# A change to a kernel

A Trainium2 kernel in raw Bass. Each change is traced through the code before it is run; then its result is given, and at the end why.

## The inputs

From the reference program:

~~~python
D_MODEL = 1024
BATCH = 1
SEQ = 256
DEPTH = 2
GMLP_GROUPS = 8
GMLP_GROUP_DIM = 64
GMLP_WIDTH = GMLP_GROUPS * GMLP_GROUP_DIM
CHUNK = 128
MLA_HEADS = 8
QK_NOPE_DIM = 64
QK_ROPE_DIM = 32
V_HEAD_DIM = 64
Q_LORA_RANK = 384
KV_LORA_RANK = 256
QK_HEAD_DIM = QK_NOPE_DIM + QK_ROPE_DIM
MLA_WIDTH = MLA_HEADS * V_HEAD_DIM
ROPE_THETA = 10000.0
Q_BLOCK = 128
IN_SPLITS = (
    GMLP_WIDTH,
    2 * GMLP_WIDTH,
    2 * GMLP_WIDTH + Q_LORA_RANK,
    2 * GMLP_WIDTH + Q_LORA_RANK + KV_LORA_RANK,
    2 * GMLP_WIDTH + Q_LORA_RANK + KV_LORA_RANK + QK_ROPE_DIM,
    2 * GMLP_WIDTH + Q_LORA_RANK + KV_LORA_RANK + QK_ROPE_DIM + D_MODEL,
)
IN_TOTAL = 2 * GMLP_WIDTH + Q_LORA_RANK + KV_LORA_RANK + QK_ROPE_DIM + 2 * D_MODEL
DENSE_FF = 2752
N_EXPERTS = 8
TOP_K = 2
EXPERT_FF = 3584
MOE_BLOCK = 128
N_DENSE = (DEPTH + 1) // 2
N_MOE = DEPTH // 2
EPS = 1e-6
kernel_name = "hybrid_gmlp_mla_moe_block"
_drawn_inputs = setup_inputs
def setup_inputs(seed: int = 0) -> dict:
    key = jax.random.key(seed)
    ks = iter(jax.random.split(key, 32))
    L, D = DEPTH, D_MODEL
    def nrm(shape, scale):
        return jax.random.normal(next(ks), shape, jnp.float32) * scale
    return {
        "x": nrm((BATCH, SEQ, D), 1.0),
        "c": nrm((BATCH, D), 1.0),
        "positions": jnp.broadcast_to(jnp.arange(SEQ, dtype=jnp.int32)[None, :], (BATCH, SEQ)),
        "ada_w": nrm((L, D, 6 * D), D ** -0.5),
        "ada_b": nrm((L, 6 * D), 0.02),
        "norm_mix_pre": 1.0 + nrm((L, D), 0.05),
        "norm_mix_post": 1.0 + nrm((L, D), 0.05),
        "norm_ffn_pre": 1.0 + nrm((L, D), 0.05),
        "norm_ffn_post": 1.0 + nrm((L, D), 0.05),
        "w_in": nrm((L, D, IN_TOTAL), D ** -0.5),
        "gmlp_ln_g": 1.0 + nrm((L, GMLP_WIDTH), 0.05),
        "gmlp_ln_b": nrm((L, GMLP_WIDTH), 0.02),
        "gmlp_ws": nrm((L, GMLP_GROUPS, CHUNK, CHUNK), CHUNK ** -0.5),
        "gmlp_bs": 1.0 + nrm((L, GMLP_GROUPS, CHUNK), 0.02),
        "mla_q_norm": 1.0 + nrm((L, Q_LORA_RANK), 0.05),
        "mla_w_uq": nrm((L, Q_LORA_RANK, MLA_HEADS * QK_HEAD_DIM), Q_LORA_RANK ** -0.5),
        "mla_kv_norm": 1.0 + nrm((L, KV_LORA_RANK), 0.05),
        "mla_w_ukv": nrm((L, KV_LORA_RANK, MLA_HEADS * (QK_NOPE_DIM + V_HEAD_DIM)), KV_LORA_RANK ** -0.5),
        "w_branch_a": nrm((L, GMLP_WIDTH, D), GMLP_WIDTH ** -0.5),
        "w_branch_b": nrm((L, MLA_WIDTH, D), MLA_WIDTH ** -0.5),
        "w_out": nrm((L, D, D), D ** -0.5),
        "ffn_w_gate": nrm((N_DENSE, D, DENSE_FF), D ** -0.5),
        "ffn_w_up": nrm((N_DENSE, D, DENSE_FF), D ** -0.5),
        "ffn_w_down": nrm((N_DENSE, DENSE_FF, D), DENSE_FF ** -0.5),
        "moe_router": nrm((N_MOE, D, N_EXPERTS), D ** -0.5),
        "moe_router_bias": nrm((N_MOE, N_EXPERTS), 0.01),
        "moe_w1": nrm((N_MOE, N_EXPERTS, D, EXPERT_FF), D ** -0.5),
        "moe_w3": nrm((N_MOE, N_EXPERTS, D, EXPERT_FF), D ** -0.5),
        "moe_w2": nrm((N_MOE, N_EXPERTS, EXPERT_FF, D), EXPERT_FF ** -0.5),
    }
def setup_inputs(seed=0):
    import zlib
    import numpy as np
    out = dict(_drawn_inputs(seed))
    spreads = {}
    factors = {'mla_q_norm': 5.888, 'gmlp_ln_b': 2.67}
    for name, (base, spread) in spreads.items():
        noise = np.random.default_rng([zlib.crc32(name.encode()), seed]).standard_normal(out[name].shape)
        drawn = base * np.exp(spread * noise) if base else spread * noise
        out[name] = __import__('jax').numpy.asarray(drawn.astype(out[name].dtype))
    for name, factor in factors.items():
        out[name] = (out[name] * factor).astype(out[name].dtype)
    return out
~~~

## The kernel

This version passes the check below. Parts that the changes do not touch are left out, as marked.

~~~python
import itertools
from contextlib import ExitStack
import numpy as np
import concourse.bass as bass
from concourse import mybir
P = 128
D = 1024
SEQ = 256
T = SEQ // P
K = D // P
L = 2
GROUPS, GDIM = 8, 64
GW = GROUPS * GDIM
HEADS, NOPE, ROPE, VD = 8, 64, 32, 64
QKD = NOPE + ROPE
QR, KVR = 384, 256
# ... lines 17 to 29 left out
EXPERTS = 8
# ... lines 31 to 35 left out
CH = 2048
NRAW, NHIGH = 9, 5
# ... lines 38 to 43 left out
PLACES = ONCE_AT + 2
RETURN = 52
PER_ITEM = 6 * NG
PAIRED = 58
LAST_PAIR = EXPERTS * PER_ITEM - 2
# ... lines 49 to 94 left out
        at = FF_SIZES[:j].count(w)
# ... lines 96 to 113 left out
        for a, (_, _, at) in enumerate(ADA_AT):
# ... lines 115 to 118 left out
STREAM = stream()
RAW_OF = {(kind, n, q): r for r, (kind, n, q) in enumerate(STREAM)}
NR = len(STREAM)
# ... lines 122 to 124 left out
def raw_ring():
    out, free, fills, last = [], [(0, slot) for slot in range(NRAW)], [0] * PLACES, [None] * PLACES
    def fill(slot, r, by):
        out.append((slot, fills[by], last[slot], by))
        last[slot] = r
# ... lines 130 to 141 left out
    at = {slot: n for n, slot in free}
    pairs = [(max(at[a], at[b]), a, b) for a, b in PAIRS]
    for c in range(PAIRED, ITEMS * PER_ITEM, 2):
        pairs = sorted(p for p in pairs if not (p[1] > NRAW and c >= LEAVE or p[2] == NRAW and c >= EXPERTS * PER_ITEM))
        _, a, b = pairs.pop(0)
        pairs.append((NR + c + 1 + HELD, a, b))
        fills[a] += 1
        if c == LAST_PAIR:
            fills[b] += 1
        fill(a, NR + c, a)
        fill(b, NR + c + 1, b if c == LAST_PAIR else a)
    return out
RING = raw_ring()
LAST_IN = [max(r for r, place in enumerate(RING) if place[0] == slot) for slot in range(PLACES)]
def paired(c):
    return c >= PAIRED and c != LAST_PAIR
GATES = [(l, v) for l, v in ADA if v in (G_M, G_F)]
def spot(kind, g, half=1):
    if kind == "w2":
# ... lines 161 to 164 left out
def item_order():
    out = []
    for g in range(NG):
        out += [(spot(kind, g, 0), kind, g) for kind in ("w1", "w3")]
        if g:
            out.append((spot("w2", g - 1, 0), "w2", g - 1))
# ... lines 171 to 176 stand in the diff
UNITS_ALL = EXPERTS * NG
TINY = EXPERTS - 1
TINY_CAP = P // 4
# ... lines 180 to 186 stand in the diff
        small = n in SMALL_AT
        item, g = divmod(at[small], NG)
        out.append(((SMALL_ITEMS if small else LARGE_ITEMS)[item], g))
        at[small] += 1
# ... lines 191 to 195 left out
SMALL = [i in SMALL_ITEMS for i, _ in UNITS]
# ... lines 197 to 199 left out
PREP_OF = {i: p for p, i in enumerate(PREPS)}
# ... lines 201 to 204 left out
FINISHED = {i: f + 1 for f, i in enumerate(FINISH)}
FINISH_AT = {FINAL[i] + 2: i for i in FINISH}
CLEAR_AT = PREP_AT[END][1] + 1
ROWS_OUT = {}
for _n in range(UNITS_ALL):
    if _n in FINISH_AT:
        ROWS_OUT[FINISH_AT[_n]] = 16 * (len(ROWS_OUT) + 1)
    if _n == CLEAR_AT:
        ROWS_OUT[END] = 16 * (len(ROWS_OUT) + 1)
ALL_ROWS = max(ROWS_OUT.values())
# ... lines 215 to 218 left out
def unit_chunk(n, kind, half):
    if kind == "w2":
        n += 1
    return max(6 * n - 2, 0) + {"w1": 0, "w3": 2, "w2": 4 if n < UNITS_ALL else 0}[kind] + half
# ... lines 223 to 234 left out
CQ_BANK, KR_BANK, V_BANK, U_BANK = (0, 5), (1, 6), (2, 3), (4, 7)
# ... lines 236 to 245 left out
def build(nc, A, out):
    with ExitStack() as ctx:
        def sb(name, shape, dt=f32):
            return ctx.enter_context(nc.sbuf_tensor(name, shape, dt))
        def sem(name):
            return ctx.enter_context(nc.semaphore(name))
# ... lines 252 to 261 left out
        r4 = sb("r4", [P, 4 * 512])
        r57 = sb("r57", [P, CH])
        r5, r7 = r57[:, 0:D], r57[:, D:CH]
# ... lines 265 to 277 left out
        AB = sb("scale_shift", [P, 2 * L, 2, K])
        ident = sb("ident", [P, P])
        ones = sb("ones", [P, P])
        before = sb("before", [P, P])
# ... lines 282 to 286 left out
        ms, rstd = sb("mean_sq", [P, 4]), sb("rstd", [P, 4])
# ... lines 288 to 311 left out
        ps = ctx.enter_context(nc.psum_tensor("ps", [P, 8, 512], f32))
        y_sb = r2[:, :].rearrange("p (t d) -> p t d", t=T)
# ... lines 314 to 317 left out
        scratch = r3[:, 0:T * D].rearrange("p (t d) -> p t d", t=T)
# ... lines 319 to 326 left out
        S = r4[:, :].rearrange("p (u s) -> p u s", u=4)
# ... lines 328 to 332 left out
        y_exp = r6[:, 0:T * D].rearrange("p (t d) -> p t d", t=T)
# ... lines 334 to 337 left out
        gate_f = r7
# ... lines 339 to 393 left out
        def raw_of(r, e=CH):
            slot = RING[r][0]
            if slot >= ONCE_AT:
                return (r3, r57)[slot - ONCE_AT][:, 0:e]
            if slot == HIDDEN_AT:
                return b_whole[1].rearrange("p k s -> p (k s)")[:, 0:e]
            if slot >= TURNED_AT:
                return hT_raw[slot - TURNED_AT][:, 0:e]
            if slot >= HIGH_AT:
                return hi_raw[:, slot - HIGH_AT, 0:e]
            return raw[:, row_of(slot), 0:e] if slot <= NRAW else r6[:, (slot - NRAW - 1) * CH:(slot - NRAW - 1) * CH + e]
# ... lines 405 to 409 left out
        def wait_emptied(engine, r):
            if r >= NR:
                engine.wait_ge(used, NW + r - NR + 1)
# ... lines 413 to 422 left out
        def wait_full(engine, r):
            _, fill, _, by = RING[r]
            engine.wait_ge(raw_full[by], 16 * (fill + (NRAW <= by < ONCE_AT)))
# ... lines 426 to 434 left out
        def col(at, n=1):
# ... lines 436 to 442 left out
        raw_full = [sem(f"raw_full{i}") for i in range(NRAW)] + early_in + half_in + second_in[:1] + [sem(f"once_full{i}") for i in range(2)]
# ... lines 444 to 454 left out
        var_ready, rstd_ready = sem("var_ready"), sem("rstd_ready")
        sq_done, diag_ready, xt_full = (sem(n) for n in ("sq_done", "diag_ready", "xt_full"))
# ... lines 457 to 473 left out
        m_gt, m_gtc, m_silu, m_hb, m_t, m_hh, m_h = (sem(n) for n in ("m_gt", "m_gtc", "m_silu", "m_hb", "m_t", "m_hh", "m_h"))
        m_yc, m_sc, m_acc, m_y0 = sem("m_yc"), sem("m_sc"), sem("m_acc"), sem("m_y0")
        first_hot, idx_full, idx_ready = sem("first_hot"), sem("idx_full"), sem("idx_ready")
        xr_full, xr_act, xr_dve = sem("xr_full"), sem("xr_act"), sem("xr_dve")
        bw_ready, bw_full, ov_ready, hot0_ready, x0_act = (sem(n) for n in ("bw_ready", "bw_full", "ov_ready", "hot0_ready", "x0_act"))
# ... lines 479 to 485 stand in the diff
        o_done, out_done = sem("o_done"), sem("out_done")
        v_step, v_loop, v_rows = sem("v_step"), sem("v_loop"), sem("v_rows")
        p_step = sem("p_step")
        block = ctx.enter_context(nc.Block())
        @block.sync
        def _(sp):
            sp.dma_start(c_row, A["c"]).then_inc(c_in, 16)
            for t in range(T):
                sp.dma_start(x[:, t, :], A["x"][0, t * P:(t + 1) * P, :]).then_inc(x_in[t], 16)
            def slot_free(r):
                slot, _, before_, _ = RING[r]
                if before_ is not None:
                    wait_emptied(sp, before_)
                elif slot == NRAW:
                    sp.wait_ge(brT_full, T * L)
                elif slot == NRAW + 1 or slot >= ONCE_AT:
                    sp.wait_ge(o_full, T * L)
                elif slot == NRAW + 2:
                    sp.wait_ge(mt_full, 4 * L)
                elif slot == HIDDEN_AT:
                    sp.wait_ge(used, CHUNK["m1.ab3"] + 1)
                elif slot >= TURNED_AT:
                    sp.wait_ge(used, CHUNK["m1.wo3"] + 1)
                elif slot >= HIGH_AT:
                    sp.wait_ge(used, max(s for s in range(PLAIN, NW) if (s - PLAIN) % NHIGH == slot - HIGH_AT) + 1)
            def early_load(s):
                _, t, (a, b), _ = WEIGHTS[s]
                sp.dma_start(early[s], A[t][a, b]).then_inc(early_in[s], 16)
            def first_pair(kk, arrived):
                for s in range(2):
                    _, t, (a, b), e = WEIGHTS[s]
                    at = slice(kk * e // 2, (kk + 1) * e // 2)
                    sp.dma_start(early[s][:, at], A[t][a, b][:, at]).then_inc(arrived[s], 16)
            for r, (kind, n, q) in enumerate(STREAM):
                slot_free(r)
                if kind == "first" and q < 2:
                    sp.dma_start(raw_of(r)[:, 0:D], A["w_first"][q, :, 0:D]).then_inc(half_in[q], 16)
                    sp.dma_start(raw_of(r)[:, D:CH], A["w_first"][q, :, D:CH]).then_inc(raw_full[q], 16)
                    if q == 0:
                        sp.dma_start(cols[:, :], A["cols"]).then_inc(consts_in, 16)
                    first_pair(q, (early_in, second_in)[q])
                    continue
                if kind == "first":
                    src, e = A["w_first"][q], CH
                elif kind == "ada":
                    l, v = ADA[n]
                    src, e = A["w_ada"][l, v, q], CH
                else:
                    _, t, (a, b), e = WEIGHTS[n]
                    src = A[t][a, b]
                sp.dma_start(raw_of(r, e), src).then_inc(raw_full[RING[r][0]], 16)
                if kind == "first":
                    early_load(q)
            def moe_load(c, kind, e, g):
                src = A["moe_" + kind]
                src = src[e, g] if isinstance(e, int) else src[bass.ds(e, 1), g, :, :].rearrange("e p n -> p (e n)")
                if paired(c):
                    sp.wait_ge(used, NW + max(RING[NR + c + half][2] for half in range(2)) - NR + 1)
                    sp.dma_start(pair_of(NR + c), src).then_inc(raw_full[RING[NR + c][3]], 16)
                    return
# ... lines 546 to 552 stand in the diff
                    i, g = UNITS[n]
                    moe_load(unit_chunk(n, kind, 0), kind, expert[i], g)
            def item_loads(i, e):
                for c, kind, g in item_order() + LAST:
                    moe_load(i * PER_ITEM + c, kind, e, g)
            for n, (i, g) in enumerate(UNITS):
                if g == 0 and i:
                    sp.wait_ge(experts_ready, 1)
                    expert[i] = sp.value_load(info[0:1, i:i + 1], min_val=0, max_val=EXPERTS - 1)
                unit_loads(n, ("w1", "w3"))
                if n:
# ... lines 564 to 570 stand in the diff
            sp.wait_ge(route_ready, 1)
            spare = sp.value_load(info[0:1, ITEMS:ITEMS + 1], min_val=0, max_val=SPARE)
            store(0)
            with sp.If(spare > 0):
                for i in range(EXPERTS, ITEMS):
                    with sp.If(spare > i - EXPERTS):
                        item_loads(i, sp.value_load(info[0:1, i:i + 1], min_val=0, max_val=EXPERTS - 1))
                store(1)
                sp.wait_ge(out_done, 128)
            sp.wait_ge(out_done, 64)
        @block.gpsimd
        def _(pool):
# ... lines 583 to 590 left out
            def take_gate(g, dst, s):
                pool.wait_ge(gate_out, 16 * (g + 1))
                pool.dma_start(dst[:, :], gate_rows[g:g + 1].rearrange("o p k -> o (p k)").to_broadcast([P, D])).then_inc(s, 16)
# ... lines 594 to 598 left out
            pool.memset(ident[:, :], 0.0).then_inc(p_step, 1)
# ... lines 600 to 625 left out
            def link(ins):
                steps[0] += 1
                ins.then_inc(p_step, 1)
                pool.wait_ge(p_step, steps[0])
# ... lines 630 to 704 left out
            def scatter_rows(i):
                f = FINISHED[i]
                pool.wait_ge(m_yc, f)
                small = i in SMALL_ITEMS
                if ROWS_OUT[i] > 16:
                    pool.wait_ge(rows_out, ROWS_OUT[i] - 16)
                parts = P // small_cap(i) if small else 1
                pool.indirect_dma_start(out={1: rows_y, 2: half_rows_y, 4: quarter_rows_y}[parts],
                                        out_offset=bass.IndirectOffsetOnAxis(ap=yidx[:, i:i + 1], axis=0),
                                        in_=y_rows[small][:, 0:D // parts], in_offset=None,
                                        bounds_check=K_TOP * SEQ * parts - 1, oob_is_err=False).then_inc(rows_out, 16)
            def clear_rows(i):
# ... lines 717 to 719 left out
                pool.wait_ge(rows_out, ROWS_OUT[i] - 16)
                pool.indirect_dma_start(out=half_rows_y, out_offset=bass.IndirectOffsetOnAxis(ap=yidx[:, i:i + 1], axis=0),
                                        in_=no_rows, in_offset=None,
                                        bounds_check=2 * K_TOP * SEQ - 1, oob_is_err=False).then_inc(rows_out, 16)
            for n in range(UNITS_ALL):
                if n in FINISH_AT:
                    scatter_rows(FINISH_AT[n])
                if n == CLEAR_AT:
# ... lines 728 to 739 stand in the diff
                for c, dst in enumerate((y_exp[:, t, :], y_second[t][:, :])):
                    at = K_TOP * t + c
                    pool.indirect_dma_start(out=dst, out_offset=None, in_=rows_y[0:K_TOP * SEQ],
                                            in_offset=bass.IndirectOffsetOnAxis(ap=final_row[:, at:at + 1], axis=0),
                                            bounds_check=K_TOP * SEQ - 1, oob_is_err=False).then_inc(y_in, 16)
        @block.scalar
        def _(act):
            done = [PLAIN]
            def hi_part(s):
# ... lines 749 to 753 left out
                act.activation(high_of(s, e), raw_of(r, e), ACT.Copy).then_inc(hi_done, 1)
# ... lines 755 to 760 left out
            def moe_hi(*chunks):
                for c in chunks:
                    if c in SPLIT_NO:
                        r, s = NR + c, split_at(c)
                        wait_full(act, r)
                        act.wait_ge(used, split_used(s - NHIGH))
                        act.activation(high_of(s), raw_of(r), ACT.Copy).then_inc(hi_done, 1)
            def item_hi(i, lo_c, hi_c):
                moe_hi(*range(i * PER_ITEM + lo_c, i * PER_ITEM + hi_c))
            roots, sums = [0], [0]
            def std(acc, at):
                roots[0] += 1
                act.wait_ge(var_ready, roots[0])
                act.wait_ge(sq_done, sums[0])
                act.activation(rstd[:, at:at + 1], acc[:, 1:2], ACT.Sqrt, bias=acc[:, 0:1]).then_inc(rstd_ready, 1)
            def root(n, at=0):
                roots[0] += 1
                act.wait_ge(var_ready, roots[0])
                act.activation(rstd[:, at:at + n], ms[:, at:at + n], ACT.Sqrt).then_inc(rstd_ready, 1)
# ... lines 780 to 783 left out
            def square_half(dst, src, half, acc):
                act.activation(dst, src, ACT.Square, scale=D ** -0.5, accum_out=acc[:, half:half + 1]).then_inc(sq_done, 1)
# ... lines 786 to 803 left out
            def h_high(m, t, b):
                k0 = 2 * b
                if b == 2:
                    act.wait_ge(xt_full, 4 * m + 2 * t + 2)
                    for k in (k0, k0 + 1):
                        a = act.activation(hf[:, k, t * P:(t + 1) * P], ps[:, X_BANK[t] + 1, (k - 4) * P:(k - 3) * P], ACT.Identity,
                                           scale=AB[:, m, 0, k:k + 1], bias=AB[:, m, 1, k:k + 1])
# ... lines 811 to 828 left out
            def h_first(k):
# ... lines 830 to 832 left out
                act.activation(h0[:, k, :], ps[:, X_FIRST[b], (k % 2) * SEQ:(k % 2 + 1) * SEQ], ACT.Identity,
                               scale=AB[:, 0, 0, k:k + 1], bias=AB[:, 0, 1, k:k + 1]).then_inc(hf_ready, 1)
# ... lines 835 to 843 left out
            def mixer(l):
# ... lines 845 to 871 left out
                for kk in range(LATC):
                    act.wait_ge(latT_full, 3 * l + kk // 2 + 1)
                    at = COL_QN + l * QC + kk if kk < QC else COL_KVN + l * KC + kk - QC
                    act.activation(bTh[:, kk, :], ps[:, [5, 6, 0][kk // 2], (kk % 2) * SEQ:(kk % 2 + 1) * SEQ],
                                   ACT.Identity, scale=col(at)).then_inc(latTh_ready, 1)
# ... lines 877 to 903 left out
                def exps(u):
                    heads, keys = (4, P) if u < 2 else (2, SEQ)
                    act.wait_ge(nmx_ready, 6 * l + UNIT_AT[u] + 1)
                    for h in range(heads):
                        m = act.activation(S[:, u % 4, h * keys:(h + 1) * keys], S[:, u % 4, h * keys:(h + 1) * keys],
                                           ACT.Exp, bias=nmx[:, u, h:h + 1], scale=QKD ** -0.5,
                                           accum_out=psum_p[:, u, h:h + 1])
# ... lines 911 to 1005 left out
            act.activation(r4[:, 1024:1024 + T * EXPERTS], r4[:, 1024:1024 + T * EXPERTS], ACT.Exp).then_inc(ex_done, 1)
            def first_scaled(h):
                act.wait_ge(m_gath, h + 1)
                for kk in (2, 3):
                    k = 4 * h + kk
                    m = act.activation(x_small(0)[:, k, :], ps[:, GATHER_BANK[k // 2], (k % 2) * P:(k % 2) * P + HALF_CAP], ACT.Identity,
                                       scale=AB[:, 3, 0, k:k + 1], bias=AB[:, 3, 1, k:k + 1])
                m.then_inc(x0_act, 1)
            def rows_scaled(i, h):
# ... lines 1015 to 1023 left out
                for kk in range(4):
                    k = 4 * h + kk
                    cap = small_cap(i) if small else P
                    m = act.activation(x_small(i)[:, k, 0:cap] if small else x_staged[:, k, :],
                                       ps[:, 3, kk * P:kk * P + cap], ACT.Identity,
                                       scale=AB[:, 3, 0, k:k + 1], bias=AB[:, 3, 1, k:k + 1])
                m.then_inc(m_xf, 1)
            def rows_hi(i, h):
# ... lines 1032 to 1035 left out
                else:
                    act.wait_ge(used, NW + max(LAST_IN[TURNED_AT:HIDDEN_AT]) - NR + 1)
# ... lines 1038 to 1049 left out
            def weighted_y(i):
                small, before_ = i in SMALL_ITEMS, same_kind_before(FINISH, i)
                act.wait_ge(used, NW + unit_chunk(FINAL[i], "w2", 1) + 1)
                if before_ is not None:
                    act.wait_ge(rows_out, ROWS_OUT[before_])
                if small:
                    w = D * small_cap(i) // P
                    act.activation(y_rows[True][:, 0:w], ps[:, 6, 0:w], ACT.Identity, scale=held[:, i, 2:3]).then_inc(m_yc, 1)
                else:
                    act.activation(y_rows[False].rearrange("p (c s) -> p c s", c=2), ps[:, 4:6, :], ACT.Identity,
                                   scale=held[:, i, 2:3]).then_inc(m_yc, 1)
            def up_done(n, kind):
                act.wait_ge(used, NW + unit_chunk(n, kind, 1) + 1)
            def unit(n):
# ... lines 1064 to 1082 left out
                if (i, g) == (END, 3):
                    act.wait_ge(m_gt, 1)
                    act.activation(r4[:, 512:512 + SEQ], ps[:, 3, 0:SEQ], ACT.Copy).then_inc(m_gtc, 1)
# ... lines 1086 to 1101 left out
            def spare_item(i):
# ... lines 1103 to 1109 left out
                for g in range(NG):
# ... lines 1111 to 1116 left out
                    if g == 3:
                        act.wait_ge(m_gt, i - (EXPERTS - 2))
                        act.activation(r4[:, 512:512 + SEQ], ps[:, 7, 0:SEQ], ACT.Copy).then_inc(m_gtc, 1)
# ... lines 1120 to 1123 left out
            def last_y():
                act.wait_ge(rows_out, ROWS_OUT[LARGE_ITEMS[-1]])
                act.wait_ge(used, NW + EXPERTS * PER_ITEM)
                act.activation(r5[:, 0:512], ps[:, 6, :], ACT.Copy).then_inc(m_yc, 1)
            def drain(i):
                act.wait_ge(m_y0, i - (EXPERTS - 1))
                act.activation(r5[:, 0:512], ps[:, 4, :], ACT.Copy).then_inc(m_yc, 1)
                act.wait_ge(used, i * PER_ITEM + (NW + PER_ITEM))
                act.activation(r5[:, 512:1024], ps[:, 5, :], ACT.Copy).then_inc(m_yc, 1)
            def y_half(q):
                act.activation(scratch[:, q // 2, (q % 2) * 512:(q % 2 + 1) * 512], y_exp[:, q // 2, (q % 2) * 512:(q % 2 + 1) * 512],
                               ACT.Square, scale=D ** -0.5, accum_out=ms[:, q:q + 1]).then_inc(sq_done, 1)
            for h in range(2):
                first_scaled(h)
            for n in range(UNITS_ALL):
                unit(n)
# ... lines 1140 to 1147 stand in the diff
            spare = act.value_load(info[0:1, ITEMS:ITEMS + 1], min_val=0, max_val=SPARE)
            with act.If(spare > 0):
                for i in range(EXPERTS, ITEMS):
                    with act.If(spare > i - EXPERTS):
# ... lines 1152 to 1154 left out
                for q in range(4):
                    y_half(q)
# ... lines 1157 to 1159 left out
        def _(dve):
            steps = [0]
            def link(ins):
                steps[0] += 1
                ins.then_inc(v_step, 1)
                dve.wait_ge(v_step, steps[0])
            done = [PLAIN]
            def ada_quarter(a, q):
# ... lines 1168 to 1170 left out
                for kk in range(2):
                    w = raw_of(r)[:, kk * D:(kk + 1) * D]
                    k = 2 * q + kk
                    m = dve.scalar_tensor_tensor(w, w, 1.0, cbc[:, :], ALU.mult, ALU.mult, accum_out=av[:, k:k + 1])
# ... lines 1175 to 1221 left out
            def lo_part(s):
                r, e = RAW_OF["w", s, 0], WEIGHTS[s][3]
                dve.wait_ge(hi_done, s - PLAIN + 1)
                dve.tensor_tensor(low_of(r, e), raw_of(r, e), high_of(s, e).bitcast(f32), ALU.subtract).then_inc(raw_done, 1)
# ... lines 1226 to 1233 left out
            roots = [0]
            def root(n):
                link(dve.tensor_scalar(ms[:, 0:n], ms[:, 0:n], EPS, None, ALU.add))
                dve.reciprocal(ms[:, 0:n], ms[:, 0:n]).then_inc(var_ready, 1)
                roots[0] += 1
                dve.wait_ge(rstd_ready, roots[0])
            def mean_square(src, scratch, at, width):
                return dve.scalar_tensor_tensor(scratch, src, 1.0 / width, src, ALU.mult, ALU.mult, accum_out=ms[:, at:at + 1])
            def moe_lo(*chunks):
                for c in chunks:
                    if c in SPLIT_NO:
                        r, s = NR + c, split_at(c)
                        dve.wait_ge(hi_done, s - PLAIN + 1)
                        dve.tensor_tensor(low_of(r), raw_of(r), high_of(s).bitcast(f32), ALU.subtract).then_inc(raw_done, 1)
            def item_lo(i, lo_c, hi_c):
                moe_lo(*range(i * PER_ITEM + lo_c, i * PER_ITEM + hi_c))
            squares = [0]
            def diagonal(t):
                dve.tensor_scalar(diag[:, t, :], ident[:, :], rstd[:, T + t:T + t + 1], None, ALU.mult).then_inc(diag_ready, 1)
# ... lines 1253 to 1267 left out
            def guard(acc):
                squares[0] += 2
                dve.wait_ge(sq_done, squares[0] - 1)
# ... lines 1271 to 1274 left out
            def mixed(n, t, last, gate):
                if t:
                    dve.wait_ge(used, CHUNK[last] + 1)
# ... lines 1278 to 1290 left out
            def residual(n, t):
                dve.wait_ge(rstd_ready, roots[0])
# ... lines 1293 to 1295 left out
            def turned(t):
                guard(msx[:, t, :])
                dve.wait_ge(rstd_ready, roots[0])
# ... lines 1299 to 1301 left out
                else:
                    for half in range(2):
                        at = slice(half * 512, (half + 1) * 512)
                        dve.tensor_scalar(y_sb[:, t, at], x[:, t, at], rstd[:, T + t:T + t + 1], None, ALU.mult).then_inc(xs_ready, 1)
            def turnover(n, last, gate, arrived, l):
# ... lines 1307 to 1315 left out
                dve.wait_ge(rstd_ready, roots[0])
# ... lines 1317 to 1335 left out
            for t in range(T):
                dve.wait_ge(x_in[t], 16)
                dve.scalar_tensor_tensor(y_sb[:, t, :], x[:, t, :], 1.0 / D, x[:, t, :], ALU.mult, ALU.mult,
                                         accum_out=msx[:, t, 1:2]).then_inc(x_squared, 1)
# ... lines 1340 to 1541 left out
            dve.wait_ge(rstd_ready, roots[0])
# ... lines 1543 to 1550 left out
            dve.wait_ge(rstd_ready, roots[0])
# ... lines 1552 to 1687 left out
            def hidden(n):
                dve.wait_ge(m_silu, n + 1)
                dve.wait_ge(used, NW + unit_chunk(n, "w3", 1) + 1)
# ... lines 1691 to 1697 left out
            def small_hidden(n):
                dve.wait_ge(m_silu, n + 1)
                dve.wait_ge(used, NW + unit_chunk(n, "w3", 1) + 1)
                w = up_width(n)
                dve.tensor_tensor(h_small[:, 0:w], h_small[:, 0:w], ps[:, 1, 0:w], ALU.mult).then_inc(m_sm, 1)
# ... lines 1703 to 1711 left out
            def add_y(i, q, bank=7):
                ya = y_exp[:, q // 2, (q % 2) * 512:(q % 2 + 1) * 512]
                if q == 0 and i >= EXPERTS:
                    dve.wait_ge(m_acc, (i - (EXPERTS - 1)) * 4)
                dve.wait_ge(m_sc, (i - (EXPERTS - 1)) * 4 + q + 1)
                dve.tensor_tensor(ya, ya, ps[:, bank, :], ALU.add).then_inc(m_acc, 1)
            def written_rows():
# ... lines 1719 to 1721 left out
                for t in range(T):
                    for c in range(K_TOP):
                        at = slice(K_TOP * t + c, K_TOP * t + c + 1)
                        link(dve.scalar_tensor_tensor(ex[:, t, :], rank[:, t, :], float(c), lg[:, t, :], ALU.is_equal, ALU.mult,
                                                      accum_out=there[:, at]))
# ... lines 1727 to 1795 left out
            def drain(i):
                for q in range(4):
                    add_y(i, q, DRAIN[q])
                dve.wait_ge(m_acc, (i - (EXPERTS - 1)) * 4 + 4)
                dve.memset(small[:, 0:1], 0.0)
            def y_inverse(t):
                squares[0] += 2
                dve.wait_ge(sq_done, squares[0])
                link(dve.scalar_tensor_tensor(ms[:, 2 * t:2 * t + 1], ms[:, 2 * t:2 * t + 1], EPS, ms[:, 2 * t + 1:2 * t + 2],
                                              ALU.add, ALU.add))
                dve.reciprocal(ms[:, t:t + 1], ms[:, 2 * t:2 * t + 1]).then_inc(var_ready, 1)
                roots[0] += 1
            def gated(t):
                return dve.tensor_tensor(y_sb[:, t, :], y_exp[:, t, :], gate_f[:, :], ALU.mult)
            def last_residual(t):
                for half in range(2):
                    at = slice(half * 512, (half + 1) * 512)
                    dve.scalar_tensor_tensor(o_sb[:, t, at], y_sb[:, t, at], rstd[:, t:t + 1], x[:, t, at],
                                             ALU.mult, ALU.add).then_inc(o_done, 1)
            first_x()
            for n in range(UNITS_ALL):
                unit(n)
            dve.wait_ge(y_in, 16 * T * K_TOP)
            for t in range(T):
# ... lines 1820 to 1839 stand in the diff
                        drain(i)
                dve.memset(small[:, 1:2], 0.0).then_inc(sum_ready, 1)
                gated(0)
                link(gated(1))
# ... lines 1844 to 1851 stand in the diff
                pe.matmul(o, wh, mh, start=first, stop=False)
                pe.matmul(o, wh, ml, start=False, stop=False)
                return pe.matmul(o, wl, mh, start=False, stop=last)
            def chunk(name):
# ... lines 1856 to 1868 left out
            def scaled_turn(m):
                for k in range(K):
                    if k % 4 == 0:
                        pe.wait_ge(xs_ready, 1 + 2 * (m - 1) + k // 4 + 1)
                    a = pe.transpose(ps[:, X_BANK[1] + k // 4, (k % 4) * P:(k % 4 + 1) * P], y_sb[:, 1, k * P:(k + 1) * P], ident[:, :])
# ... lines 1874 to 1893 left out
            def block_products(k):
                pe.wait_ge(hf_ready, k + 1)
                parts = (("ck", QR + KVR + ROPE, ((CQ_BANK, 0, QR), (KR_BANK, QR, KVR + ROPE))), ("v", GW, ((V_BANK, 0, GW),)))
# ... lines 1897 to 2268 left out
            def gather(i, part, bank=7):
                for kk in range(4):
                    k = 4 * part + kk
                    for t in range(T):
                        m = pe.matmul(ps[:, bank, kk * P:(kk + 1) * P], x[:, t, k * P:(k + 1) * P], r4[:, t * P:(t + 1) * P],
                                      start=(t == 0), stop=(t == T - 1))
                m.then_inc(m_gath, 1)
            def slot_rows(i):
# ... lines 2277 to 2284 left out
                for t in range(T):
                    m = pe.matmul(ps[:, 4 if p < 3 else 3, 0:4], r4[:, 512 + t * P:512 + (t + 1) * P], vals[:, t, :], start=(t == 0), stop=(t == T - 1))
                m.then_inc(idx_full, 1)
            def turn_rows(i, h):
# ... lines 2289 to 2292 left out
                for kk in range(4):
                    k = 4 * h + kk
                    for t in range(T):
                        m = pe.matmul(ps[:, 3, kk * P:kk * P + width], x[:, t, k * P:(k + 1) * P], r4[:, t * P:t * P + width],
                                      start=(t == 0), stop=(t == T - 1))
                m.then_inc(m_gath, 1)
            def moe_part(c):
                pe.wait_ge(raw_done, NR + SPLIT_NO[c] + 1)
                return high_of(split_at(c)), low_of(NR + c)
# ... lines 2302 to 2307 stand in the diff
                width = total * cap // P
                for q in range(P // cap):
                    m = pe.matmul(ps[q * cap:(q + 1) * cap, bank, 0:width], stationary,
                                  w[:, at + q * width:at + (q + 1) * width], start=first, stop=last)
                return m
            def small_up(n, kind):
                i, g = UNITS[n]
                for half in range(2):
                    if kind == "w1" and g == 0 and i:
                        pe.wait_ge(m_xf, 2 * PREP_OF[i] + half - 1)
                    w = whole_part(unit_chunk(n, kind, half))
# ... lines 2319 to 2325 left out
            def unit_up(n, kind):
# ... lines 2327 to 2331 left out
                for half in range(2):
                    if kind == "w1" and g == 0:
                        pe.wait_ge(m_x, 2 * (i - 1) + half + 1)
                    wh, wl = moe_part(unit_chunk(n, kind, half))
# ... lines 2336 to 2340 left out
            def unit_turn(n):
                if SMALL[n]:
                    pe.wait_ge(m_sm, N_SMALL[n + 1])
                else:
                    pe.wait_ge(m_hb, N_LARGE[n + 1])
                src = h_small if SMALL[n] else h_large
                for c in range(up_width(n) // P if SMALL[n] else 4):
                    m = pe.transpose(ps[:, 2, c * P:(c + 1) * P], src[:, c * P:(c + 1) * P], ident[:, :])
                m.then_inc(m_t, 1)
            def unit_down(n, turn_next=False):
                i, g = UNITS[n]
                small = SMALL[n]
                if g == 0:
                    before_ = same_kind_before(FINISH + [END], i)
                    if before_ is not None:
                        pe.wait_ge(m_yc, FINISHED[before_])
                    elif not small:
                        pe.wait_ge(idx_ready, 3)
# ... lines 2359 to 2366 stand in the diff
                                       g == 0 and c == 0, g == NG - 1 and c == 3)
                        m.then_inc(used, 1)
                        if turn_next and half == 0:
                            unit_turn(n + 1)
                    return
                for half in range(2):
                    wh, wl = moe_part(unit_chunk(n, "w2", half))
                    for cc, q in itertools.product(range(2), range(2)):
                        c = 2 * half + cc
                        w = slice(cc * D + q * 512, cc * D + (q + 1) * 512)
# ... lines 2377 to 2404 left out
            def spare_item(i):
# ... lines 2406 to 2417 left out
                pe.wait_ge(m_acc, (i - (EXPERTS - 1)) * 4)
# ... lines 2419 to 2436 left out
            def spare_down(i, g, turn_next=False, last=False):
                pe.wait_ge(m_h, i * NG + g + 1)
                for half in range(2):
                    wh, wl = part(i, PER_ITEM - 2 + half if g == NG - 1 else spot("w2", g, half))
                    order = [(cc, q) for cc in range(2) for q in range(2)]
                    if last and half:
                        order = [(cc, q) for q in range(2) for cc in range(2)]
                    for cc, q in order:
                        c = 2 * half + cc
                        k = 4 * (g % 2) + c
                        w = slice(cc * D + q * 512, cc * D + (q + 1) * 512)
                        m = three(ps[:, 4 + q, :], bTh[:, k, 0:P], bTl[:, k, 0:P], wh[:, w], wl[:, w],
                                  g == 0 and c == 0, g == NG - 1 and c == 3)
                        if last and half and (cc, q) == (1, 0):
# ... lines 2451 to 2454 left out
            def scatter(i, q, bank=7):
                if q and bank == 7:
                    pe.wait_ge(m_acc, (i - (EXPERTS - 1)) * 4 + q)
                m = pe.matmul(ps[:, bank, :], r4[:, 512 + (q // 2) * P:512 + (q // 2 + 1) * P], r5[:, (q % 2) * 512:(q % 2 + 1) * 512],
                              start=True, stop=True)
                m.then_inc(m_sc, 1)
            def drain(i):
                spare_down(i, NG - 1, last=True)
                pe.wait_ge(m_gtc, i - (EXPERTS - 2))
                for q in range(4):
                    if q < 2:
                        pe.wait_ge(m_yc, EXPERTS + 2 * (i - EXPERTS) + q + 1)
                    scatter(i, q, DRAIN[q])
            def last_scatter():
                pe.wait_ge(m_gtc, 1)
# ... lines 2470 to 2479 stand in the diff
            spare = pe.value_load(info[0:1, ITEMS:ITEMS + 1], min_val=0, max_val=SPARE)
            with pe.If(spare > 0):
                for i in range(EXPERTS, ITEMS):
                    with pe.If(spare > i - EXPERTS):
                        spare_item(i)
                        drain(i)
OUT_SHAPE = (1, SEQ, D)
# ... lines 2487 to 2498 left out
def lay_out(i):
    w_in = i["w_in"]
    u, v, cq, kr, ga, gb = np.split(w_in, np.cumsum([GW, GW, QR, KVR + ROPE, D]), axis=-1)
# ... lines 2502 to 2553 left out
~~~

## The check

Each version is built for the chip and then run in the instruction-level simulator with its race detector on. The run must end, and the outputs must be finite and agree with the reference within bounds. A version can fail by a data race, a semaphore race, a deadlock, NaN or inf, wrong values, a read of memory that it has not written, or a refusal by the build. The simulator fills memory that was never written with NaN and refuses most reads of bytes that still belong to an earlier tile.

## Change 1, to the kernel above

~~~diff
--- before.py
+++ after.py
@@ -171,6 +171,7 @@
     return out
 LAST = [(PER_ITEM - 2, "w2", NG - 1)]
 DRAIN = (7, 0, 1, 2)
+SUM_BANK = (3, 4, 5, 7)
 LARGE = 5
 HALF_CAP = P // 2
 K_TOP = 2
@@ -180,7 +181,7 @@
 SMALL_ITEMS = (0, 5, TINY, 6)
 LARGE_ITEMS = tuple(range(1, LARGE))
 SMALL_AT = (0, 1, 2, 3, 4, 5, 6, 7, 8, 9, 11, 13, 16, 19,
-            22, 25, 28, 31, 34, 37, 41, 44, 47, 49, 52, 53, 54, 55)
+            22, 25, 28, 31, 34, 37, 41, 45, 50, 51, 52, 53, 54, 55)
 def units():
     out, at = [], [0, 0]
     for n in range(UNITS_ALL):
@@ -479,7 +480,7 @@
         x0_dve = sem("x0_dve")
         ym_done, xh_done, hf_dve, hbt_full, rs_ready = (sem(n) for n in ("ym_done", "xh_done", "hf_dve", "hbt_full", "rs_ready"))
         rows_out, y_in, y_whole = sem("rows_out"), sem("y_in"), sem("y_whole")
-        m_sm = sem("m_sm")
+        m_sm, last_half_in = sem("m_sm"), sem("last_half_in")
         rows_marked, y_cleared = sem("rows_marked"), sem("y_cleared")
         tiny_slots = sem("tiny_slots")
         small_ready, experts_ready, half_ready = sem("small_ready"), sem("experts_ready"), sem("half_ready")
@@ -546,7 +547,11 @@
                 for half in range(2):
                     r = NR + c + half
                     slot_free(r)
-                    sp.dma_start(raw_of(r), src[:, half * CH:(half + 1) * CH]).then_inc(raw_full[RING[r][3]], 16)
+                    parts = 2 if c + half == LAST_PAIR + 1 else 1
+                    for q in range(parts):
+                        at, w = q * CH // parts, CH // parts
+                        landed = last_half_in if parts == 2 and q == 0 else raw_full[RING[r][3]]
+                        sp.dma_start(raw_of(r)[:, at:at + w], src[:, half * CH + at:half * CH + at + w]).then_inc(landed, 16)
             expert = {0: 0}
             def unit_loads(n, kinds):
                 for kind in kinds:
@@ -564,7 +569,7 @@
                     unit_loads(n - 1, ("w2",))
             unit_loads(UNITS_ALL - 1, ("w2",))
             def store(n):
-                for i, (t, half) in enumerate(((1, 0), (1, 1), (0, 0), (0, 1))):
+                for i, (t, half) in enumerate(((0, 0), (0, 1), (1, 0), (1, 1))):
                     sp.wait_ge(o_done, 4 * n + i + 1)
                     at = slice(half * 512, (half + 1) * 512)
                     sp.dma_start(out[0, t * P:(t + 1) * P, at], o_sb[:, t, at]).then_inc(out_done, 16)
@@ -728,12 +733,14 @@
                     clear_rows(END)
                     wait_emptied(pool, LAST_IN[ONCE_AT + 1])
                     take_gate(3, gate_f, gate_f_in)
-            pool.wait_ge(rows_out, ALL_ROWS)
             pool.wait_ge(m_gath, 2 * EXPERTS)
             wait_emptied(pool, LAST_IN[NRAW + 1])
             for t in range(T):
+                if t:
+                    pool.wait_ge(rows_out, ROWS_OUT[TINY])
                 pool.memset(y_second[t][:, :], 0.0).then_inc(y_cleared, 1)
             pool.memset(y_exp, 0.0).then_inc(y_cleared, 1)
+            pool.wait_ge(rows_out, ALL_ROWS)
             pool.wait_ge(rows_marked, 1)
             pool.wait_ge(y_cleared, T + 2)
             for t in range(T):
@@ -1140,8 +1147,9 @@
             act.activation(warm[:, :], warm[:, :], ACT.Sqrt)
             last_y()
             for q in range(4):
-                act.wait_ge(m_acc, q + 1)
-                y_half(q)
+                act.wait_ge(m_sc, q + 1)
+                act.activation(scratch[:, q // 2, (q % 2) * 512:(q % 2 + 1) * 512], ps[:, SUM_BANK[q], :],
+                               ACT.Square, scale=D ** -0.5, accum_out=ms[:, q:q + 1]).then_inc(sq_done, 1)
                 if q % 2:
                     root(1, q // 2)
             act.wait_ge(route_ready, 1)
@@ -1820,20 +1828,22 @@
                 dve.tensor_tensor(y_exp[:, t, :], y_exp[:, t, :], y_second[t][:, :], ALU.add).then_inc(y_whole, 1)
             dve.wait_ge(y_whole, T)
             dve.wait_ge(gate_f_in, 16 * L)
-            for q in range(3):
-                add_y(EXPERTS - 1, q, DRAIN[q])
-            y_inverse(0)
-            add_y(EXPERTS - 1, 3, DRAIN[3])
-            dve.wait_ge(m_acc, 4)
-            gated(1)
-            y_inverse(1)
-            link(gated(0))
-            dve.wait_ge(rstd_ready, roots[0])
-            last_residual(1)
-            last_residual(0)
+            for t in range(T):
+                for half in range(2):
+                    q = 2 * t + half
+                    dve.wait_ge(sq_done, squares[0] + half + 1)
+                    m = dve.tensor_tensor(y_sb[:, t, half * 512:(half + 1) * 512], ps[:, SUM_BANK[q], :], gate_f[:, half * 512:(half + 1) * 512],
+                                          ALU.mult)
+                y_inverse(t)
+            link(m)
+            for t in range(T):
+                dve.wait_ge(rstd_ready, roots[0] - T + t + 1)
+                last_residual(t)
             spare = dve.value_load(info[0:1, ITEMS:ITEMS + 1], min_val=0, max_val=SPARE)
             with dve.If(spare > 0):
                 dve.wait_ge(out_done, 64)
+                for q in range(4):
+                    dve.tensor_copy(y_exp[:, q // 2, (q % 2) * 512:(q % 2 + 1) * 512], ps[:, SUM_BANK[q], :]).then_inc(m_acc, 1)
                 for i in range(EXPERTS, ITEMS):
                     with dve.If(spare > i - EXPERTS):
                         spare_item(i)
@@ -1844,8 +1854,8 @@
                 y_inverse(0)
                 y_inverse(1)
                 dve.wait_ge(rstd_ready, roots[0])
+                last_residual(0)
                 last_residual(1)
-                last_residual(0)
         @block.tensor
         def _(pe):
             def three(o, wh, wl, mh, ml, first, last):
@@ -2302,6 +2312,9 @@
             def whole_part(c):
                 wait_full(pe, NR + c)
                 return raw_of(NR + c)
+            def half_part(c):
+                pe.wait_ge(last_half_in, 16)
+                return raw_of(NR + c)
             def part(i, c):
                 return moe_part(i * PER_ITEM + c)
             def beside(bank, total, cap, stationary, w, at, first, last):
@@ -2359,8 +2372,11 @@
                 pe.wait_ge(m_h, n + 1)
                 if small:
                     for half in range(2):
-                        w = whole_part(unit_chunk(n, "w2", half))
+                        last = unit_chunk(n, "w2", half) == LAST_PAIR + 1
+                        w = half_part(LAST_PAIR + 1) if last else whole_part(unit_chunk(n, "w2", half))
                         for cc in range(2):
+                            if last and cc:
+                                w = whole_part(LAST_PAIR + 1)
                             cap, turned = small_cap(i), up_width(n) // P
                             c = 2 * half + cc
                             m = beside(6, D, cap, hT_small(n)[:, c % turned, c // turned * cap:(c // turned + 1) * cap], w, cc * D,
@@ -2470,10 +2486,17 @@
                 pe.wait_ge(m_yc, EXPERTS)
                 for q in range(4):
                     at = slice(q % 2 * HALF_CAP, (q % 2 + 1) * HALF_CAP)
-                    pe.matmul(ps[:, DRAIN[q], :], r4[at, 512 + q // 2 * P:512 + (q // 2 + 1) * P], r5[at, 0:512],
-                              start=True, stop=True).then_inc(m_sc, 1)
+                    pe.matmul(ps[:, SUM_BANK[q], :], r4[at, 512 + q // 2 * P:512 + (q // 2 + 1) * P], r5[at, 0:512],
+                              start=False, stop=True).then_inc(m_sc, 1)
+            def first_sums():
+                pe.wait_ge(m_gtc, 1)
+                pe.wait_ge(m_yc, EXPERTS - 1)
+                pe.wait_ge(y_whole, T)
+                for q in range(4):
+                    pe.matmul(ps[:, SUM_BANK[q], :], ident[:, :], y_exp[:, q // 2, q % 2 * 512:(q % 2 + 1) * 512], start=True, stop=False)
             for n in range(UNITS_ALL):
                 unit(n)
+            first_sums()
             unit_down(UNITS_ALL - 1)
             last_scatter()
             pe.wait_ge(route_ready, 1)
~~~

### Trace

1. The hunks, in order.
- `SUM_BANK = (3, 4, 5, 7)`: a new PSUM bank tuple.
- `SMALL_AT`: small units move from 44, 47, 49 to 45, 50, 51.
- New semaphore `last_half_in`.
- `moe_load`: chunk `LAST_PAIR + 1` loads as two DMAs, the first on `last_half_in`, the second on `raw_full[RING[r][3]]`.
- `store`: order becomes t = 0, then t = 1 (`o_done`, `o_sb`).
- Pool: the `rows_out >= ALL_ROWS` wait moves below the memsets of `y_second` and `y_exp`; t = 1 gets `rows_out >= ROWS_OUT[TINY]`.
- ACT: squares read `ps[:, SUM_BANK[q], :]` behind `m_sc`, not `y_exp` behind `m_acc`.
- DVE: `add_y` goes; `y_sb` comes from PSUM behind `sq_done`; `y_inverse` and `last_residual` run for t = 0, 1.
- DVE spare branch: PSUM is copied to `y_exp`, raising `m_acc`; residual order is swapped.
- PE: `half_part`, used in `unit_down`.
- PE: `last_scatter` uses `start=False` on `SUM_BANK`; new `first_sums` seeds those banks.

2. Split load. By shape NG = 3584 / 512 = 7, so `PER_ITEM` = 42, `UNITS_ALL` = 56 and `LAST_PAIR` = 334. `unit_chunk(55, "w2", half)`: n becomes 56, giving 6·56 − 2 + 0 + half = 334, 335. `paired(334)` is false, so the loop runs and 335 is split into columns 0:1024 and 1024:2048. Is the count on `raw_full` kept? It still gets one 16 for this chunk. PE waits `last_half_in >= 16` before cc = 0, which reads from `at = 0` over D columns, and calls `whole_part(335)` before cc = 1. Spare items load chunks from 336 upward, so `last_half_in` is raised once.

3. Unit order. Small units are the items (0, 5, 7, 6), seven each. Positions 41, 45, 50 to 55 are the last eight, so item 7 (TINY) now ends at 41 as before, and item 6 takes 45, 50 to 55. Large units number 28. The last one moves from 51 to 49, so `FINISH_AT` for item 4 becomes 51. `last_y` waits on `ROWS_OUT[LARGE_ITEMS[-1]]` and copies bank 6; item 6, whose units come last, is the END item. `ROWS_OUT` is computed from these tables. `PREP_AT` and `FINAL` are left out.

4. Can `first_sums` deadlock? It waits `y_whole >= T` before `unit_down(55)`. The chain is DVE `y_in >= 64`, then the pool gathers, then `rows_out >= ALL_ROWS`, `m_gath >= 16` and `wait_emptied(pool, LAST_IN[NRAW + 1])`. The last scatter needs `m_yc` from `weighted_y(4)`, which needs `used` for unit 49's w2. The emptied wait needs chunk 334 or 335 not to sit in slot NRAW + 1. The ring drops pairs with `p[1] > NRAW` from `LEAVE` on; `LEAVE` and `PAIRS` are left out. DVE's `unit(55)` precedes its `y_in` wait and needs the up chunks. No printed wait leads back to chunks 334 or 335.

5. Are banks 3, 4, 5, 7 free at `first_sums`? Banks 4:6 are last read by `weighted_y(4)`. `m_yc >= EXPERTS - 1` = 7 counts all seven finished items, so that read is complete. Bank 3 is read by ACT's copy for `(END, 3)`, covered by `m_gtc >= 1`. It is also read by `rows_scaled`, whose `m_xf` PE waits on in `unit` at `(END, 3)`. Bank 7 was already written by `last_scatter` under `DRAIN[0]`. `unit_down(55)` writes bank 6 alone.

6. Accumulation. The Trainium skill, "PSUM — Partial Sum Buffer", states that a first matmul clears the bits of its own bank only, and that a later one without the flag adds where bits are set. `first_sums` writes all 128 partitions × 512 columns of each bank. `beside(6, ...)` uses `start=True` only when g == 0. `last_scatter` then adds. ident.T @ `y_exp` plus the scatter equals the old `add_y` result. `y_exp` is written by DVE before `y_whole`, which PE waits on. Consecutive scatters alternate row tiles 0:64 and 64:128, and they land in four different banks.

7. ACT and DVE on one bank. ACT reads bank q after `m_sc >= q + 1`. DVE waits `sq_done >= squares[0] + half + 1`. With S as the starting value the waits are S+1 and S+2, then `y_inverse(0)` sets S+2, then S+3 and S+4. Each DVE read follows ACT's square of the same bank. While DVE reads bank 3, ACT reads 4 and PE writes 5 or 7, so they stay disjoint.

8. The `ms` columns. ACT writes `ms[:, q]` for q = 0 to 3. `y_inverse(0)` waits S+2, links the sum in column 0, and writes the reciprocal to column 0. ACT's `root(1, 0)` waits `var_ready` and reads column 0. `y_inverse(1)` waits S+4, sums columns 2 and 3, and writes `ms[:, 1:2]`. Does that overwrite anything in use? The linked sum of `y_inverse(0)` finished its read of column 1, and root 0 does not read it. The cycle check: ACT q0, q1, root 0 needs only DVE's first `y_inverse`, which needs S+2. It closes.

9. `link(m)`. Here `m` is the last `tensor_tensor`, emitted before `y_inverse(1)`, whose inner link takes count N+1. `m` is given N+2 afterwards. Both increments come from DVE, with `m` earlier in the queue. The wait for N+1 inside `y_inverse(1)` can therefore be met by `m`'s increment, while the linked sum `ms[:, 2:3]` has not completed. The reciprocal then reads `ms[:, 2:3]`.

10. Following that through. Before `m`, `v_step` = N. Queue order is `m` (+1), wait `sq_done`, the `scalar_tensor_tensor` (+1), `wait_ge(v_step, N+1)`, the reciprocal. `m` alone brings the value to N+1, so the wait passes with no tie to the sum. The Trainium skill, "VectorE: DVE Perf Modes", warns that a read-after-write between two consecutive DVE ops with no semaphore sees stale data. Here the write and the read of `ms[:, 2:3]` are consecutive, and the semaphore no longer orders them. The later wait for N+2 comes after the reciprocal. The wait value itself is met by one definite increment, since the VectorE queue is strict FIFO, so the symptom is an unordered access rather than an ambiguous wait.

11. Remaining places. `last_residual(t)` waits for root t with `roots[0] - 2 + t + 1`, and `o_done` order matches the new `store` order in both branches. In the spare branch the four copies supply `m_acc` 1 to 4, which `spare_item` waits on. The pool memsets lose `ALL_ROWS`. The aliases of `y_second` and `y_rows` are left out, and t = 1 is covered by `ROWS_OUT[TINY]`.

12. Weighing. The PSUM rework, the split load and the store order close on printed lines. The misplaced `link(m)` leaves the reciprocal's read of `ms[:, 2:3]` unordered with its write on every run, outside any branch. A semaphore-race label is the lesser possibility. The forecast is a data race on `ms` in `y_inverse(1)`.

Verdict before the run: it fails with a data race (chance of passing: 10 in 100).

### Result

The version failed with a data race.

~~~text
RaceCondition: Single-core race (core 0)
READ(mean_sq) without proper synchronization with prior op WRITE(mean_sq) which is DVE instruction #988, but this READ is only synchronized with DVE instructions through #987.
Prior Instruction I-5866 : DVE TensorScalarPtr wait:S[sq_done]>=28 out=[dt.float32@mean_sq_set+2:[[4, 128], [1, 1]]] in=[dt.float32@mean_sq_set+2:[[4, 128], [1, 1]], 0.000001, dt.float32@mean_sq_set+3:[[4, 128], [1, 1]]] op0=AluOpType.add reverse0=False op1=AluOpType.add reverse1=False apply_transpose=False is_tensor_scalar_addr=False is_scalar_tensor_tensor=True is_tensor_tensor_scan=False negate_second_output=False  update:S[v_step]++1
Current Instruction I-5868 : DVE Reciprocal wait:S[v_step]>=149 out=[dt.float32@mean_sq_set+1:[[4, 128], [1, 1]]] in=[dt.float32@mean_sq_set+2:[[4, 128], [1, 1]]]  update:S[var_ready]++1
~~~

## Trying a fix

Step 9 found this fault. The READ is I-5868, the reciprocal into column 1, whose `v_step` >= 149 the late `link(m)` lets `m`, #987, satisfy. The unsynchronized WRITE is I-5866, #988, the sum in column 2. Each `m` needs its `link` before `y_inverse(t)`.

~~~diff
--- before.py
+++ after.py
@@ -1835,6 +1835,6 @@
                     m = dve.tensor_tensor(y_sb[:, t, half * 512:(half + 1) * 512], ps[:, SUM_BANK[q], :], gate_f[:, half * 512:(half + 1) * 512],
                                           ALU.mult)
+                link(m)
                 y_inverse(t)
-            link(m)
             for t in range(T):
                 dve.wait_ge(rstd_ready, roots[0] - T + t + 1)
~~~

Increments and waits on `v_step` now follow emission order: 148 for the first `m`, 149 for its sum, 150 for the second `m`, 151 for its sum. Each reciprocal therefore waits for its own sum, and both halves of `y_sb` are complete before `last_residual`. The added wait concerns only an issued DVE instruction, so it closes no cycle. The remaining risk is a fault hidden in the final residual, the stores or the left-out aliases; it looks small. Chance of passing: 88 in 100.

The patched version passed the check.

The pass confirms that the named pair is now ordered and that no further fault shows on this input's paths; the patched version was not run on a chip. It cures the fault. "Each `m` needs its `link`" is false. The `link` inside `y_inverse(1)` waits for a sum that follows all four products on the in-order DVE queue, so once that wait counts its own sum it also covers the products before `last_residual`. Both waits of `link(m)` are more than the fault needs: taking the late `link(m)` away would also leave 149 to the sum (this was not run). Nothing else of the change is lost.

## Why change 1 failed

The rule is in the code: a `link` wait is sure to cover its instruction only if `v_step` increments are numbered in queue order. In the passing kernel the same two lines of `y_inverse` were safe because `link(gated(0))` emitted and numbered its instruction together.

A chip is exposed too (not run): the Trainium skill, "VectorE: DVE Perf Modes", reports stale reads between consecutive DVE ops that no semaphore orders, and a stale `ms[:, 2:3]` gives a wrong `rstd` for t = 1.

The trace in hindsight. Steps 9 and 10 decided it, and they hold. Steps 3, 4 and 11 rested on left-out lines (`FINAL`, `PREP_AT`, `LEAVE`, `PAIRS`, the aliases of `y_second`); step 5 closed bank 7 only on its earlier use under `DRAIN[0]`. The patched version keeps all those lines, so in the simulator the doubts about a deadlock at `first_sums`, about bank 7 and about the earlier memsets are settled for the paths this input takes. The message also confirms the label that step 12 preferred: a data race. The trace named no second fault, and none appeared.

To carry over. Where a helper counts semaphore increments in Python and attaches one to an instruction emitted earlier, check that no other call of that helper lies between the emission and the call; otherwise the wait in between can be met by the wrong instruction.
